# A change to a kernel

A Trainium2 kernel in raw Bass. Each change is traced through the code before it is run; then its result is given, and at the end why.

## The inputs

From the reference program:

~~~python
D_MODEL = 1024
BATCH = 1
SEQ = 256
DEPTH = 2
CTX_LEN = 256
GRID_W = 64
N_DIR = 2
N_BRANCH = 3
BRANCH_WIDTH = 512
RMS_EPS = 1e-6
NEG_INF = -1e30
RWKV_HEAD = 64
RWKV_HEADS = BRANCH_WIDTH // RWKV_HEAD
RWKV_DECAY_LORA = 64
RWKV_A_LORA = 64
RWKV_V_LORA = 32
RWKV_G_LORA = 128
RWKV_LNX_EPS = 64e-5
NA_HEAD = 64
NA_HEADS = BRANCH_WIDTH // NA_HEAD
NA_WIN_R = 8
NA_WIN_C = 16
NA_QC = 16
NA_BAND = NA_QC + NA_WIN_C
NA_NCB = GRID_W // NA_QC
MLSTM_HEADS = 4
MLSTM_DQK = 64
MLSTM_DV = BRANCH_WIDTH // MLSTM_HEADS
MLSTM_CHUNK = 64
GATE_CAP = 15.0
ROPE_ROT = MLSTM_DQK // 4
ROPE_BASE = 10000.0
N_EXPERTS = 64
TOP_K = 8
N_GROUPS = 8
TOPK_GROUPS = 4
D_EXPERT = 128
D_SHARED = 256
ROUTED_SCALE = 2.5
RWKV_COLS = 3 * BRANCH_WIDTH + N_DIR * RWKV_DECAY_LORA + N_DIR * RWKV_A_LORA + RWKV_G_LORA
NA_COLS = 3 * BRANCH_WIDTH
MLSTM_QK = MLSTM_HEADS * MLSTM_DQK
MLSTM_COLS = 2 * MLSTM_QK + 2 * BRANCH_WIDTH + 2 * N_DIR * MLSTM_HEADS
GATE_COLS = N_BRANCH * D_MODEL
~~~

The reference program's inputs, by name, type and shape:

~~~text
x: float32 [1, 256, 1024]
c: float32 [1, 1024]
ctx: float32 [1, 256, 1024]
c_ctx: float32 [1024]
w_ada: float32 [2, 1024, 6144]
b_ada: float32 [2, 6144]
norm1_g: float32 [2, 1024]
norm2_g: float32 [2, 1024]
w_in: float32 [2, 1024, 8080]
rw_mu: float32 [2, 1920]
rw_w0: float32 [2, 2, 512]
rw_w2: float32 [2, 2, 64, 512]
rw_a0: float32 [2, 2, 512]
rw_a2: float32 [2, 2, 64, 512]
rw_k_k: float32 [2, 512]
rw_k_a: float32 [2, 512]
rw_r_k: float32 [2, 8, 64]
rw_g2: float32 [2, 128, 512]
rw_lnx_g: float32 [2, 512]
rw_lnx_b: float32 [2, 512]
rw_v0: float32 [1, 512]
rw_v1: float32 [1, 512, 32]
rw_v2: float32 [1, 32, 512]
na_qn_g: float32 [2, 64]
na_kn_g: float32 [2, 64]
na_rpb: float32 [2, 8, 15, 31]
ml_i_bias: float32 [2, 2, 4]
ml_f_bias: float32 [2, 2, 4]
ml_norm_g: float32 [2, 512]
w_branch: float32 [2, 3, 512, 1024]
w_out: float32 [2, 1024, 1024]
moe_router: float32 [2, 1024, 64]
moe_bias: float32 [2, 64]
moe_w_gate: float32 [2, 64, 1024, 128]
moe_w_up: float32 [2, 64, 1024, 128]
moe_w_down: float32 [2, 64, 128, 1024]
sh_w_gate: float32 [2, 1024, 256]
sh_w_up: float32 [2, 1024, 256]
sh_w_down: float32 [2, 256, 1024]
~~~

## The kernel

This version passes the check below. Parts that the changes do not touch are left out, as marked.

~~~python
from contextlib import ExitStack
import numpy as np
import concourse.bass as bass
from concourse import mybir
F32 = mybir.dt.float32
U32 = mybir.dt.uint32
ALU = mybir.AluOpType
ACT = mybir.ActivationFunctionType
AX = mybir.AxisListType
P = 128
D = 1024
KD = D // P
SEQ = 256
# ... lines 14 to 17 left out
KC = C // P
GRID_W = 64
HD = 64
HEADS = C // HD
L = 64
# ... lines 23 to 28 left out
TOP_K = 8
GROUPS = 8
TOPK_GROUPS = 4
ROUTED_SCALE = 2.5
SLOTS = 128
HALF = SLOTS // 2
HEAVY = (40, 16)
BODIES = (1, 2)
NO_TOKEN = 1 << 20
RMS_EPS = 1e-6
LNX_EPS = 64e-5
GATE_CAP = 15.0
NEG = -1e30
DECAY = float(np.exp(-0.5))
LEVELS = (1, 2, 4, 8, 16, 32)
R_T, K_T, V_T, WD_T, AD_T, GD_T, GATE_T = 0, 4, 8, 12, 13, 14, 15
NQ_T, NK_T, MQ_T, MK_T, MO_T = 0, 4, 8, 10, 12
PAR = {}
def _par_layout():
    at = 0
    for name, n in (("n1", KD), ("n2", KD), ("bada", 6 * KD), ("mu", 15), ("w0", 2 * KC), ("a0", 2 * KC), ("kk", KC),
                    ("ka", KC), ("rk", KC), ("lg", KC), ("lb", KC), ("v0", KC), ("mg", KC), ("qn", 1), ("kn", 1),
                    ("ib", 1), ("fb", 1)):
        PAR[name] = (at, n)
        at += n
    return at
NPAR = _par_layout()
CST = {}
def _cst_layout():
    at = 0
    for name, n in (("ident", P), ("ones", P), ("blk", P), ("perm", P), ("cos", SEQ), ("sin", SEQ),
                    ("mra0", P), ("mra1", P), ("lev0", 6 * L), ("lev1", 6 * L), ("eye", L), ("reset", KC * L),
                    ("segres", T), ("eps", 4), ("sgn", 2), ("ecol", 1)):
        CST[name] = (at, n)
        at += n
    return at
NCST = _cst_layout()
NMLC = 2 * P + 8 * P
MV = P + 1
def constants():
    c = np.zeros((P, NCST), np.float32)
    def put(name, a):
        at, n = CST[name]
        c[:a.shape[0], at:at + n] = a.reshape(a.shape[0], n)
    put("ident", np.eye(P))
    put("ones", np.ones((P, P)))
    half = np.arange(P) // HD
    put("blk", (half[:, None] == half[None, :]).astype(np.float32))
    perm = np.zeros((P, P))
    cos, sin = np.zeros((P, SEQ)), np.zeros((P, SEQ))
    t = np.arange(SEQ)
    pos = np.stack([t // GRID_W, t % GRID_W]).astype(np.float32)
    inv = (np.float32(10000.0) ** (-np.arange(16, dtype=np.float32) / np.float32(16))).astype(np.float32)
    for p in range(P):
        axis, second, i = (p % HD) // 32, (p % 32) // 16, p % 16
        ang = (pos[axis] * inv[i]).astype(np.float32)
        cos[p], sin[p] = np.cos(ang), np.sin(ang)
        perm[p - 16 if second else p + 16, p] = 1.0 if second else -1.0
    put("perm", perm)
    put("cos", cos)
# ... lines 89 to 102 stand in the diff
    put("segres", np.broadcast_to((np.arange(T) % SEQ != 0).astype(np.float32), (P, T)))
    put("eps", np.broadcast_to(np.array([RMS_EPS, LNX_EPS, 0, 0], np.float32), (P, 4)))
    row = np.arange(P)[:, None]
    put("ecol", (row - (E_ROUTED - 1)).astype(np.float32))
    put("sgn", np.concatenate([np.where(row < 4, 1.0, -1.0), np.where(row < 4, 0.0, 1.0)], 1))
    m = np.zeros((P, NMLC), np.float32)
    key, query = np.arange(P)[:, None], np.arange(P)[None, :]
    for d in range(2):
        m[:, d * P:(d + 1) * P] = np.where(key <= query if d == 0 else key >= query, 0.0, NEG)
    for r in range(8):
        m[r, (2 + r) * P:(3 + r) * P] = 1.0
    return c, m
class Signal:
    def __init__(self, sem, base=0):
        self.sem = sem
        self.base = base
    def at(self, n):
        return self.base + n
    def advance(self, n):
        self.base += n
class Kit:
    def __init__(self, nc):
        self.nc, self.free, self.used, self.count = nc, [], [], 0
    def signals(self, *names, fresh=False):
        out = []
        for n in names:
            self.count += 1
            if fresh or not self.free:
                s = Signal(self.nc.alloc_semaphore(f"{n}_{self.count}"))
            else:
                s = self.free.pop(0)
            if not fresh:
                self.used.append(s)
            out.append(s)
        return out
    def end_stage(self):
        self.free += self.used
        self.used = []
    def cst(self, name, rows=P):
        at, n = CST[name]
        return self.cst_sb[0:rows, at:at + n]
    def par(self, l, name, rows=P):
        at, n = PAR[name]
        return self.par_sb[0:rows, l * NPAR + at:l * NPAR + at + n]
ADA_FIRST = 4
ADA_BLOCKS = [(l, b) for l in range(DEPTH) for b in range(12)][ADA_FIRST:]
def finish_modulation(dve, k, l, b, s, psT, turned_view):
    dve.tensor_tensor(k.mod[:, l, s, b * 4:(b + 1) * 4], turned_view, k.par(l, "bada")[:, b * 4:(b + 1) * 4], ALU.add)
def scale_modulation(dve, k, l, b):
    at, g = {2: (1, "n1"), 3: (1, "n1"), 8: (4, "n2"), 9: (4, "n2")}[b]
    for s in range(2):
        last = dve.scalar_tensor_tensor(
            out=k.mod[:, l, s, b * 4:(b + 1) * 4], in0=k.mod[:, l, s, b * 4:(b + 1) * 4], scalar=1.0,
            in1=k.par(l, g)[:, b * 4 - at * KD:(b + 1) * 4 - at * KD], op0=ALU.add, op1=ALU.mult)
    return last
def stage_modulation(nc, k):
    cst_in, silu, zeroed, block_done, row_out, turned, *ada_in = k.signals(
        "ada_cst_in", "ada_silu", "ada_zeroed", "ada_block", "ada_row", "ada_turned",
        *[f"ada_in{j}" for j in range(ADA_FIRST)])
    with ExitStack() as ctx:
# ... lines 163 to 165 left out
        row = ctx.enter_context(nc.sbuf_tensor("mod_row", [P, 512], F32))
# ... lines 167 to 170 left out
            def _(sp):
                sp.dma_start(cv[:], k.d_c).then_inc(cst_in.sem, 16)
                for j in range(ADA_FIRST):
                    sp.dma_start(ring[:, j], k.d_ada[0, j].rearrange("p (k n) -> p k n", k=KD)
                                 ).then_inc(ada_in[j].sem, 16)
                sp.dma_start(k.cst_sb[:], k.d_cst).then_inc(cst_in.sem, 16)
                sp.dma_start(k.par_sb[:], k.d_par).then_inc(cst_in.sem, 16)
            @block.scalar
            def _(act):
                act.wait_ge(cst_in.sem, cst_in.at(48))
                act.activation(sg[:], cv[:], ACT.Sigmoid).then_inc(silu.sem, 1)
                act.wait_ge(block_done.sem, block_done.at(1))
                act.activation(row[:], ps[:], ACT.Copy).then_inc(row_out.sem, 1)
            @block.tensor
            def _(pe):
                pe.wait_ge(silu.sem, silu.at(2))
                pe.wait_ge(zeroed.sem, zeroed.at(1))
                for j in range(ADA_FIRST):
                    pe.wait_ge(ada_in[j].sem, ada_in[j].at(16))
                for c in range(KD):
                    for j in range(ADA_FIRST):
                        last = pe.matmul(ps[32 * j:32 * j + 2], k.silu[:, c], ring[:, j, c], start=c == 0,
                                         stop=c == KD - 1)
                last.then_inc(block_done.sem, 1)
                pe.wait_ge(row_out.sem, row_out.at(1))
                for q in range(4):
                    last = pe.transpose(psT[:, q], row[:, q * P:(q + 1) * P], k.cst("ident"))
                last.then_inc(turned.sem, 1)
            @block.vector
            def _(dve):
                dve.memset(ps[:], 0.0).then_inc(zeroed.sem, 1)
                dve.wait_ge(silu.sem, silu.at(1))
                dve.tensor_tensor(k.silu[:], sg[:], cv[:], ALU.mult).then_inc(silu.sem, 1)
                dve.wait_ge(turned.sem, turned.at(1))
                for s in range(2):
                    for b in range(ADA_FIRST):
                        finish_modulation(dve, k, 0, b, s, psT, psT[:, :, 32 * b + s])
                dve.drain()
                for b in (2, 3):
                    scale_modulation(dve, k, 0, b)
# ... lines 211 to 226 left out
                def _(sp):
                    for c in range(KD):
                        sp.dma_start(x[:, c], x_source[:, c]).then_inc(x_in.sem, 16)
            if x_home is not None:
                @block.sync
                def _(sp):
                    sp.dma_start(x_home, x[:]).then_inc(x_saved.sem, 16)
                    sp.wait_ge(x_saved.sem, x_saved.at(16))
# ... lines 235 to 253 left out
            def _(dve):
                dve.wait_ge(root_done.sem, root_done.at(1))
                dve.reciprocal(rstd[:, t0:T], rstd[:, t0:T])
                dve.drain()
                for c in range(KD):
                    dve.tensor_tensor(tmp[:, c, t0:T], x[:, c, t0:T], rstd[:, t0:T], ALU.mult).then_inc(scaled.sem, 1)
            @block.tensor
            def _(pe):
                for c in range(KD):
                    pe.wait_ge(sq_done.sem, sq_done.at(c + 1))
                    last = pe.matmul(ps[:, 0:N], k.cst("ones"), tmp[:, c, t0:T], start=c == 0, stop=c == KD - 1)
                last.then_inc(sum_done.sem, 1)
# ... lines 266 to 271 left out
def stage_projection(nc, k, l, h, pr, pn, vna, vml):
# ... lines 273 to 279 left out
    with ExitStack() as ctx:
# ... lines 281 to 284 left out
        if NA:
            aring = ctx.enter_context(nc.sbuf_tensor("ada_ring2", [P, 3, KD, 512], F32))
            row = ctx.enter_context(nc.sbuf_tensor("mod_row2", [P, 2, P], F32))
# ... lines 288 to 352 left out
            def _(act):
                def row_out(a):
                    act.wait_ge(ada_done.sem, ada_done.at(a + 1))
                    if a >= 2:
                        act.wait_ge(ada_turned.sem, ada_turned.at(a - 1))
                    act.activation(row[:, a % 2], psA[:, 0:P], ACT.Copy).then_inc(ada_out.sem, 1)
                for n in range(4 * NBLK):
                    act.wait_ge(tile_done.sem, tile_done.at(n + 1))
                    if n < 36:
                        dst = (pr if n < 16 else pn if n < 32 else vna)[:, n % (16 if n < 32 else 4)]
                        act.activation(dst, ps[:, n % NB], ACT.Copy).then_inc(tile_out.sem, 1)
                    else:
                        act.activation(vml[:, n % 4, :, 0:P], ps[:, n % NB].rearrange("p (h v) -> p h v", h=ML_HEADS),
                                       ACT.Copy).then_inc(tile_out.sem, 1)
                    if NA and n % 2:
                        row_out(n // 2)
            @block.vector
            def _(dve):
                if NA:
                    dve.memset(psA[:], 0.0).then_inc(zeroed.sem, 1)
                for a, (ml, b) in enumerate(ada):
                    dve.wait_ge(ada_turned.sem, ada_turned.at(a + 1))
                    for s in range(2):
                        finish_modulation(dve, k, ml, b, s, psT, psT[:, s:P:32])
                    dve.drain()
                    if b in (2, 3, 8, 9):
                        scale_modulation(dve, k, ml, b)
                    dve.memset(k.scratch[:, 0:1], 0.0).then_inc(ada_mod.sem, 1)
# ... lines 381 to 419 left out
            def _(sp):
                sp.dma_start(bias[:], k.d_nab[l].rearrange("p (h q n) -> p h q n", h=HEADS, q=2)
                             ).then_inc(bias_in.sem, 16)
# ... lines 423 to 569 left out
def stage_mlstm(nc, k, l, pr, pn, vml):
# ... lines 571 to 580 left out
    with ExitStack() as ctx:
# ... lines 582 to 619 left out
        with nc.Block(no_gpsimd_drain=True) as block:
            @block.sync
            def _(sp):
                sp.dma_start(mc[:], k.d_mlc).then_inc(cst_in.sem, 16)
            @block.gpsimd
            def _(pool):
                for d in range(2):
                    pool.memset(w[:, d], 0.0)
                pool.memset(vml[:, :, :, P:MV], 1.0).then_inc(zeroed.sem, 1)
# ... lines 629 to 686 left out
            def _(dve):
# ... lines 688 to 709 left out
                dve.tensor_tensor(g[:], ig[:], b[:], ALU.subtract)
# ... lines 711 to 835 left out
def stage_rwkv_features(nc, k, l, pr, sg, aa, kk, ka, g):
# ... lines 837 to 845 left out
    with ExitStack() as ctx:
# ... lines 847 to 864 left out
        with nc.Block(no_gpsimd_drain=True) as block:
            @block.sync
            def _(sp):
                sp.dma_start(lw[:], k.d_lora[l]).then_inc(w_in.sem, 16)
                if l:
                    sp.dma_start(vf[:], k.d_vf).then_inc(vf_moved.sem, 16)
                else:
                    sp.wait_ge(shifted.sem, shifted.at(NT))
                    sp.dma_start(k.d_vf, pr[:, V_T:V_T + KC]).then_inc(vf_moved.sem, 16)
                    sp.wait_ge(vf_moved.sem, vf_moved.at(16))
            @block.scalar
            def _(act):
# ... lines 877 to 883 left out
                for n, (kind, d, c) in enumerate(jobs):
# ... lines 885 to 888 left out
                    elif kind == "a":
                        last = act.activation(aa[:, d, c], ps[:, n % 4], ACT.Sigmoid,
                                              bias=k.par(l, "a0")[:, d * KC + c:d * KC + c + 1])
                    elif kind == "g":
                        last = act.activation(g[:, c], ps[:, n % 4], ACT.Copy)
                    elif kind == "v1":
# ... lines 895 to 904 left out
            def _(dve):
                mu = k.par(l, "mu")
                dve.tensor_scalar(m1[:], mu, -1.0, 1.0, ALU.mult, ALU.add)
                dve.tensor_scalar(oka[:], k.par(l, "ka"), -1.0, 1.0, ALU.mult, ALU.add)
# ... lines 909 to 925 left out
                for c in range(KC):
                    dve.tensor_scalar(kk[:, c], pr[:, K_T + c], k.par(l, "kk")[:, c:c + 1], None, ALU.mult)
# ... lines 928 to 930 left out
                    dve.tensor_tensor(sq[:, c % 2], kk[:, c], kk[:, c], ALU.mult).then_inc(ksq_done.sem, 1)
                for c in range(KC):
                    dve.tensor_scalar(ka[:, c], pr[:, K_T + c], k.par(l, "ka")[:, c:c + 1], None, ALU.mult)
                    dve.tensor_scalar(pr[:, K_T + c], pr[:, K_T + c], oka[:, c:c + 1], None, ALU.mult)
                for c in range(KC):
# ... lines 936 to 940 left out
                    dve.tensor_tensor(kk[:, c], kk[:, c], root[:, c % 2], ALU.mult).then_inc(kk_done.sem, 1)
                if l:
                    dve.wait_ge(vf_moved.sem, vf_moved.at(16))
                    dve.wait_ge(lora_out.sem, lora_out.at(len(jobs)))
                    for c in range(KC):
                        dve.tensor_tensor(vf[:, c], vf[:, c], pr[:, V_T + c], ALU.subtract)
# ... lines 947 to 953 left out
            def _(pe):
                pe.wait_ge(w_in.sem, w_in.at(16))
                pe.wait_ge(act_done.sem, act_done.at(2))
                for n, (kind, d, c) in enumerate(jobs):
# ... lines 958 to 964 left out
                    elif kind == "g":
                        last = pe.matmul(o, g2[:, c * P:(c + 1) * P], pr[:, GD_T], start=True, stop=True)
                    elif kind == "v1":
# ... lines 968 to 984 left out
def stage_rwkv_scan(nc, k, l, pr, pn, sg, aa, kk, ka, y):
    names = ("gates", "exps", "feats", "mats", "turned", "masked", "parts", "tok", "cmask", "x", "xi", "nn", "nout",
             "rhs", "rhsout", "u", "uout", "sy", "yout", "state")
    per_step = dict(gates=1, exps=1, feats=1, mats=1, turned=1, masked=1, parts=1, tok=1, cmask=3, x=6, xi=6, nn=5,
                    nout=5, rhs=1, rhsout=1, u=1, uout=1, sy=1, yout=1, state=1)
    sem = [dict(zip(names, k.signals(*[f"scan{d}_{n}" for n in names]))) for d in range(2)]
    (waited,) = k.signals("scan_waited", fresh=True)
    NCH = SEQ // L
    with ExitStack() as ctx:
# ... lines 994 to 997 left out
        E = sb("E", [P, KC, L])
        R = sb("R", [P, KC, L])
        Z = sb("Z", [P, KC, L])
        vst = sb("vst", [P, KC, L])
        ex = sb("ex", [P, 4, KC, L])
        bb, kd, S2 = E, R, Z
        ra = [sb("ra", [P, KC, 2, L]),
              [pn[:, NK_T + d].rearrange("p (c a n) -> p c a n", c=KC, a=2) for d in range(2)]]
        hat = sb("hat", [P, KC, 3, L])
        pri = sb("pri", [P, KC, 3, L])
        M = sb("M", [P, 2, KC, P])
        at = sb("at", [P, KC, L])
# ... lines 1010 to 1022 left out
        psA = [ps[d][:, 0:2].rearrange("p b (h n) -> p b h n", n=P) for d in range(2)]
        psX = [half(d, 0, 0) for d in range(2)]
        psN = [half(d, 0, 1) for d in range(2)]
        psNT = [half(d, 1, 0) for d in range(2)]
        psR = [half(d, 3, 1) for d in range(2)]
        psBK = [[half(d, 2 + o, 0) for o in range(2)] for d in range(2)]
        psV = [[half(d, 2 + o, 1) for o in range(2)] for d in range(2)]
        psAV = [half(d, 2, 1) for d in range(2)]
        psU = [half(d, 2, 0) for d in range(2)]
        psS = [half(d, 2, 1) for d in range(2)]
        psY = [half(d, 3, 0) for d in range(2)]
        def columns(d, seg, i):
            return bass.ds(seg * SEQ + (i * L if d == 0 else (NCH - 1) * L - i * L), L)
        def w(eng, d, name, seg, i, n=1):
            s, m = sem[d][name], per_step[name]
            eng.wait_ge(s.sem, s.at(n) + (seg * NCH + i) * m)
        eye = k.cst("eye").unsqueeze(1).broadcast_to([P, KC, L])
        with nc.Block(no_gpsimd_drain=True) as block:
            @block.scalar
            def _(act):
                def exponentials(d, seg, i):
                    w(act, d, "gates", seg, i)
                    incl, excl, prime = (F, E, R) if d == 0 else (Z, R, E)
                    act.activation(wl[i % 2][d][:], F[d][:, :, L - 1], ACT.Exp, scale=-DECAY)
                    act.activation(ex[d][:, 0], incl[d][:], ACT.Exp, scale=-DECAY)
                    act.activation(ex[d][:, 1], excl[d][:], ACT.Exp, scale=-DECAY)
                    act.activation(ex[d][:, 2], incl[d][:], ACT.Exp, scale=DECAY)
                    act.activation(ex[d][:, 3], prime[d][:], ACT.Exp, scale=-DECAY).then_inc(sem[d]["exps"].sem, 1)
                def step(seg, i):
                    for d in range(2):
                        w(act, d, "masked", seg, i)
                        act.activation(at[d][0:HD], M[d][0:HD, 0, :, L:P], ACT.Copy)
                        act.activation(at[d][HD:P], M[d][HD:P, 1, :, L:P], ACT.Copy
                                       ).then_inc(sem[d]["parts"].sem, 1)
                    for m in range(1, 6):
                        for d in range(2):
                            w(act, d, "nn", seg, i, m)
                            if m < 5:
                                act.activation(N[d][:], psN[d], ACT.Copy)
                            act.activation(NT[d][:], psNT[d], ACT.Copy).then_inc(sem[d]["nout"].sem, 1)
                        if m == 1:
                            for d in range(2):
                                w(act, d, "turned", seg, i)
                                act.activation(bk[d][:, 0:HEADS:2], psBK[d][0], ACT.Copy)
                                act.activation(bk[d][:, 1:HEADS:2], psBK[d][1], ACT.Copy)
                                act.activation(uv[d][HD:P, 0:HEADS:2], psV[d][0][HD:P], ACT.Copy)
                                act.activation(uv[d][0:HD, 1:HEADS:2], psV[d][1][0:HD], ACT.Copy
                                               ).then_inc(sem[d]["tok"].sem, 1)
                        if m <= 2 and i + 1 < NCH:
                            exponentials(m - 1, seg, i + 1)
                    for d in range(2):
                        w(act, d, "u", seg, i)
                        act.activation(uv[d][0:HD, 0:HEADS:2], psU[d][0:HD], ACT.Copy)
                        act.activation(uv[d][HD:P, 1:HEADS:2], psU[d][HD:P], ACT.Copy).then_inc(sem[d]["uout"].sem, 1)
                    for d in range(2):
                        w(act, d, "sy", seg, i)
                        act.activation(y[:, d, :, columns(d, seg, i)], psY[d], ACT.Copy
                                       ).then_inc(sem[d]["yout"].sem, 1)
                with act.Fori(0, 2) as seg:
                    for d in range(2):
# ... lines 1083 to 1088 stand in the diff
                    dve.memset(S[d][:], 0.0).then_inc(sem[d]["state"].sem, 1)
                    dve.memset(k.scratch[:, d:d + 1], 0.0).then_inc(sem[d]["yout"].sem, 1)
                dve.drain()
                def cumulate(d, seg, i):
                    col = columns(d, seg, i)
                    dve.tensor_copy(sgs[d][:], sg[:, d, :, col])
                    dve.tensor_copy(vst[d][:], pr[:, V_T:V_T + KC, col])
                    dve.drain()
                    dve.tensor_tensor_scan(F[d][:].rearrange("p c n -> p (c n)"), k.cst("reset"),
                                           sgs[d][:].rearrange("p c n -> p (c n)"), 0.0, ALU.mult, ALU.add)
                    dve.drain()
                    dve.tensor_tensor(R[d][:], F[d][:, :, L - 1:L].broadcast_to([P, KC, L]), F[d][:], ALU.subtract)
# ... lines 1101 to 1123 stand in the diff
                        return dve.tensor_tensor(cm[d][:, first:end],
                                                 at[d][:].unsqueeze(1).broadcast_to([P, end - first, KC, L]),
                                                 lev.unsqueeze(2).broadcast_to([P, end - first, KC, L]), ALU.mult)
                    def correct(d, m):
                        w(dve, d, "x", seg, i, m + 1)
                        if m == 0:
                            dve.tensor_tensor(N[d][:], psR[d], eye, ALU.add).then_inc(sem[d]["xi"].sem, 1)
                        else:
                            dve.tensor_tensor(XI[d][:], psX[d], eye, ALU.add).then_inc(sem[d]["xi"].sem, 1)
                    for d in range(2):
                        w(dve, d, "mats", seg, i)
                        lev = k.cst(f"lev{d}").rearrange("p (m n) -> p m n", m=6)[:, 0:1]
                        for o in range(2):
                            r = o * HD
                            dve.tensor_tensor(cm[d][r:r + HD, 0], psA[d][r:r + HD, o, :, L:P],
                                              lev[r:r + HD].broadcast_to([HD, KC, L]), ALU.mult)
                        dve.drain()
                        dve.tensor_tensor(NT[d][:], cm[d][:, 0], eye, ALU.add).then_inc(sem[d]["cmask"].sem, 1)
                    for d in range(2):
                        for o in range(2):
                            last = dve.tensor_tensor(M[d][:, o], psA[d][:, o],
                                                     k.cst(f"mra{d}").unsqueeze(1).broadcast_to([P, KC, P]), ALU.mult)
                        last.then_inc(sem[d]["masked"].sem, 1)
                    for d in range(2):
                        correct(d, 0)
                        w(dve, d, "parts", seg, i)
                        levels(d, 1, 2).then_inc(sem[d]["cmask"].sem, 1)
                    for d in range(2):
                        correct(d, 1)
                        levels(d, 2, 6).then_inc(sem[d]["cmask"].sem, 1)
                    for m in range(1, 6):
                        for d in range(2):
                            if m > 1:
                                correct(d, m)
                        if i + 1 < NCH:
# ... lines 1159 to 1171 stand in the diff
                    for d in range(2):
                        w(dve, d, "sy", seg, i)
                        dve.tensor_tensor(S[d][:], S2[d][:], psS[d], ALU.add).then_inc(sem[d]["state"].sem, 1)
                    dve.drain()
                with dve.Fori(0, 2) as seg:
# ... lines 1177 to 1183 stand in the diff
            def _(pe):
                heads = [(h, h // 2, (h % 2) * HD) for h in range(HEADS)]
                def wp(d, name, seg, i, n=1):
                    w(pe, d, name, seg, i, n)
                    pe.sem_inc(waited.sem, 1)
                def step(seg, i):
                    for d in range(2):
                        w(pe, d, "feats", seg, i)
                        for h, hp, r in heads:
                            o = h % 2
                            last = pe.matmul(psA[d][:, o, hp], hat[d][r:r + HD, hp, o:o + 2].rearrange("p a n -> p (a n)"),
                                             ra[i % 2][d][r:r + HD, hp].rearrange("p a n -> p (a n)"), start=True, stop=True)
                        last.then_inc(sem[d]["mats"].sem, 1)
                    for m in range(6):
                        for d in range(2):
                            if m == 0:
                                wp(d, "yout", seg, i)
                                wp(d, "cmask", seg, i)
                            elif m > 1:
                                wp(d, "nout", seg, i, m - 1)
                                if m == 2:
                                    wp(d, "cmask", seg, i, 3)
                            else:
                                wp(d, "xi", seg, i, 1)
                                wp(d, "cmask", seg, i, 2)
                            for h, hp, r in heads:
                                last = pe.matmul((psX if m else psR)[d][r:r + HD, hp], cm[d][r:r + HD, m, hp],
                                                 N[d][r:r + HD, hp] if m else k.cst("eye")[r:r + HD],
                                                 start=True, stop=True)
                            last.then_inc(sem[d]["x"].sem, 1)
                        if m == 0:
                            continue
                        if m == 1:
                            for d in range(2):
                                wp(d, "state", seg, i)
                                for h, hp, r in heads:
                                    o = h % 2
                                    pe.transpose(psBK[d][o][:, hp],
                                                 pri[d][r:r + HD, hp, o:o + 2].rearrange("p a n -> p (a n)"),
                                                 k.cst("ident")[r:r + HD, r:r + HD])
                                for h, hp, r in heads:
                                    q = HD - r
                                    last = pe.matmul(psV[d][h % 2][q:q + HD, hp], vst[d][r:r + HD, hp],
                                                     k.cst("ident")[r:r + HD, r:r + HD], start=True, stop=True)
                                last.then_inc(sem[d]["turned"].sem, 1)
                        for d in range(2):
                            wp(d, "xi", seg, i, m + 1)
                            for h, hp, r in heads:
                                if m < 5:
                                    pe.matmul(psN[d][r:r + HD, hp], NT[d][r:r + HD, hp], XI[d][r:r + HD, hp],
                                              start=True, stop=True)
                                last = pe.matmul(psNT[d][r:r + HD, hp], XI[d][r:r + HD, hp], NT[d][r:r + HD, hp],
                                                 start=True, stop=True)
                            last.then_inc(sem[d]["nn"].sem, 1)
                    for d in range(2):
                        wp(d, "tok", seg, i)
                        for h, hp, r in heads:
                            q = HD - r
                            pe.matmul(psR[d][r:r + HD, hp], ra[i % 2][d][r:r + HD, hp, 1], S[d][r:r + HD, hp],
                                      start=True, stop=True)
                            last = pe.matmul(psAV[d][r:r + HD, hp], M[d][q:q + HD, h % 2, hp, L:P], uv[d][q:q + HD, h],
# ... lines 1245 to 1253 left out
                    for d in range(2):
# ... lines 1255 to 1257 left out
                        for h, hp, r in heads:
                            pe.matmul(psY[d][r:r + HD, hp], S[d][r:r + HD, hp], ra[i % 2][d][r:r + HD, hp, 0],
# ... lines 1260 to 1264 left out
                with pe.Fori(0, 2) as seg:
                    for i in range(NCH):
                        step(seg, i)
        for d in range(2):
            for n in names:
                sem[d][n].advance(per_step[n] * 2 * NCH + (n in ("state", "yout")))
def stage_rwkv_readout(nc, k, l, pr, aa, ka, g, y):
# ... lines 1272 to 1276 left out
    with ExitStack() as ctx:
# ... lines 1278 to 1283 left out
        with nc.Block(no_gpsimd_drain=True) as block:
            @block.gpsimd
            def _(pool):
                for c in range(KC):
                    pool.tensor_tensor(t1[:, c], aa[:, 0, c, t0:T], aa[:, 1, c, t0:T], ALU.add).then_inc(both_a.sem, 1)
            @block.vector
            def _(dve):
# ... lines 1291 to 1296 left out
                for c in range(KC):
                    dve.wait_ge(both_a.sem, both_a.at(c + 1))
                    dve.tensor_tensor(t1[:, c], t1[:, c], ka[:, c, t0:T], ALU.mult)
                    dve.drain()
                    dve.scalar_tensor_tensor(out=t1[:, c], in0=pr[:, K_T + c, t0:T], scalar=2.0, in1=t1[:, c],
                                             op0=ALU.mult, op1=ALU.add)
                    dve.drain()
                    dve.scalar_tensor_tensor(out=bon[:, c], in0=t1[:, c], scalar=k.par(l, "rk")[:, c:c + 1],
                                             in1=pr[:, R_T + c, t0:T], op0=ALU.mult, op1=ALU.mult).then_inc(bon_in.sem, 1)
# ... lines 1306 to 1310 left out
                for c in range(KC):
# ... lines 1312 to 1315 left out
                    dve.tensor_tensor(pr[:, R_T + c, t0:T], y[:, 0, c, t0:T], g[:, c, t0:T], ALU.mult
                                      ).then_inc(out_done.sem, 1)
            @block.scalar
            def _(act):
                for c in range(KC):
                    act.wait_ge(cen.sem, cen.at(c + 1))
                    act.activation(sq[:, c], y[:, 0, c, t0:T], ACT.Square).then_inc(sq_done.sem, 1)
                for c in range(KC):
                    act.wait_ge(var_ps.sem, var_ps.at(c + 1))
                    act.activation(root[:, c], psV[:, c, 0:N], ACT.Ln, scale=1.0 / HD, bias=k.cst("eps")[:, 1:2]
                                   ).then_inc(logged.sem, 1)
                for c in range(KC):
                    act.wait_ge(logged.sem, logged.at(c + 1))
                    act.activation(root[:, c], root[:, c], ACT.Exp, scale=-0.5).then_inc(root_done.sem, 1)
                for c in range(KC):
                    act.wait_ge(scaled.sem, scaled.at(c + 1))
                    act.activation(y[:, 0, c, t0:T], y[:, 0, c, t0:T], ACT.Identity, scale=k.par(l, "lg")[:, c:c + 1],
                                   bias=k.par(l, "lb")[:, c:c + 1]).then_inc(affine.sem, 1)
            @block.tensor
            def _(pe):
                for c in range(KC):
                    pe.wait_ge(y_sum.sem, y_sum.at(c + 1))
                    if c >= 2:
                        pe.wait_ge(cen.sem, cen.at(c - 1))
                    pe.matmul(psM[:, c % 2, 0:N], k.cst("blk"), y[:, 0, c, t0:T], start=True, stop=True
                              ).then_inc(mean_ps.sem, 1)
                for c in range(KC):
                    pe.wait_ge(sq_done.sem, sq_done.at(c + 1))
                    pe.matmul(psV[:, c, 0:N], k.cst("blk"), sq[:, c], start=True, stop=True).then_inc(var_ps.sem, 1)
                for c in range(KC):
                    pe.wait_ge(bon_in.sem, bon_in.at(c + 1))
                    if c >= 2:
                        pe.wait_ge(bon_out.sem, bon_out.at(c - 1))
                    pe.matmul(psB[:, c % 2, 0:N], k.cst("blk"), bon[:, c], start=True, stop=True
                              ).then_inc(bon_ps.sem, 1)
# ... lines 1351 to 1353 left out
def stage_merge(nc, k, l, pr, pn, x, h, t0, x_source):
# ... lines 1355 to 1360 left out
    with ExitStack() as ctx:
# ... lines 1362 to 1368 left out
        branch = (lambda c: pr[:, R_T + c, t0:T], lambda c: pn[:, NQ_T + c, t0:T], lambda c: pn[:, MO_T + c, t0:T])
        with nc.Block(no_gpsimd_drain=True) as block:
            @block.sync
            def _(sp):
                def load(j, i):
                    sp.dma_start(ring[:, j], k.d_mg[l, bass.ds(i * 2 + j, 1)].rearrange(
                        "a p (k n) -> p (a k) n", n=P)).then_inc(ring_in[j].sem, 16)
                sp.dma_start(h[:, :, t0:T], k.d_h[:, :, t0:T]).then_inc(hx_in.sem, 16)
                load(0, 0)
                load(1, 0)
                sp.dma_start(wo[:], k.d_wo[l]).then_inc(wo_in.sem, 16)
                sp.dma_start(x[:, :, t0:T], x_source[:, :, t0:T]).then_inc(wo_in.sem, 16)
                with sp.Fori(1, KD // 2) as i:
                    for j in range(2):
                        sp.wait_ge(y_done.sem, y_done.at(3 * (j - 1)) + i * 6)
                        load(j, i)
            @block.gpsimd
            def _(pool):
                pool.memset(k.scratch[:, 0:1], 0.0).then_inc(y_used.sem, 1)
            @block.tensor
            def _(pe):
                pe.wait_ge(hx_in.sem, hx_in.at(16))
                with pe.Fori(0, KD // 2) as i:
# ... lines 1392 to 1414 left out
            def _(act):
                with act.Fori(0, KD // 2) as i:
                    for j in range(2):
                        act.wait_ge(y_used.sem, y_used.at(1 + j) + i * 2)
                        for b in range(3):
                            act.wait_ge(g_done.sem, g_done.at(3 * j + b + 1) + i * 6)
                            act.activation(gate[:, b, 0:N], psG[:, b, 0:N], ACT.Sigmoid).then_inc(g_out.sem, 1)
            @block.vector
            def _(dve):
                with dve.Fori(0, KD // 2) as i:
# ... lines 1425 to 1448 left out
def stage_dispatch(nc, k, l, x, h, t0, gj, passes, perm):
    N = T - t0
    NTT = N // P
    NE, GS = E_ROUTED, E_ROUTED // GROUPS
# ... lines 1453 to 1458 left out
    with ExitStack() as ctx:
# ... lines 1460 to 1475 left out
        one = sb("one", [NE, N])
# ... lines 1477 to 1489 left out
        col = sb("col", [NE, NE])
# ... lines 1491 to 1504 left out
        with nc.Block() as block:
            @block.sync
            def _(sp):
                sp.dma_start(wr[:], k.d_rt[l].rearrange("p (c n) -> p c n", n=NE)).then_inc(w_in.sem, 16)
                sp.dma_start(sw[:], k.d_moe[l, E_ROUTED:E_ALL].rearrange("a p (c n) -> p a c n", n=P)
                             ).then_inc(sw_in.sem, 16)
                sp.wait_ge(tab_set.sem, tab_set.at(1))
                sp.dma_start(k.d_tab.rearrange("(p n) o -> p (n o)", p=P), fill[:]).then_inc(tab_free.sem, 16)
                for tt in range(NTT):
                    sp.wait_ge(ht_out.sem, ht_out.at(2 * (tt + 1)))
                    sp.dma_start(k.d_ht[tt * P:(tt + 1) * P], ht[:, tt % 2].rearrange("p c n -> p (c n)")
                                 ).then_inc(ht_moved.sem, 16)
                    sp.wait_ge(ht_moved.sem, ht_moved.at(16 * (tt + 1)))
            @block.gpsimd
            def _(pool):
                pool.memset(fill[:], NO_TOKEN).then_inc(tab_set.sem, 1)
                pool.iota(ids[:], [[P * TOP_K, NTT], [1, TOP_K]], base=0, channel_multiplier=TOP_K).then_inc(tok_ids.sem, 1)
                pool.iota(col_i[:], [[1, NE]], base=0, channel_multiplier=0).then_inc(tok_ids.sem, 1)
                pool.wait_ge(tok_ids.sem, tok_ids.at(2))
                pool.wait_ge(tab_free.sem, tab_free.at(16))
                pool.wait_ge(placed.sem, placed.at(1))
                for tt in range(NTT):
                    for j in range(8):
                        m = tt * 8 + j
                        pool.indirect_dma_start(k.d_tab, bass.IndirectOffsetOnAxis(ap=addr[:, m:m + 1], axis=0),
                                                ids[:, tt, j:j + 1], None).then_inc(scattered.sem, 16)
                pool.wait_ge(scattered.sem, scattered.at(16 * 8 * NTT))
# ... lines 1532 to 1584 left out
            def _(act):
                act.wait_ge(s_ps.sem, s_ps.at(1))
                act.activation(sc[:], psS, ACT.Sigmoid).then_inc(s_out.sem, 1)
                for tt in range(NTT):
                    for q in range(2):
                        act.wait_ge(ht_ps.sem, ht_ps.at(2 * tt + q + 1))
                        if tt >= 2:
                            act.wait_ge(ht_moved.sem, ht_moved.at(16 * (tt - 1)))
                        act.activation(ht[:, tt % 2, q * 4:q * 4 + 4], psH[:, q], ACT.Copy).then_inc(ht_out.sem, 1)
                for j in range(2):
                    act.wait_ge(gu_done.sem, gu_done.at(j + 1))
                    act.activation(sg[:, j, 0:N], psG[:, 0, 0:N], ACT.Sigmoid).then_inc(sig_done.sem, 1)
            @block.vector
            def _(dve):
# ... lines 1599 to 1601 left out
                dve.tensor_copy(col[:], col_i[:])
# ... lines 1603 to 1654 left out
                dve.tensor_scalar(key[:], rank[:, N - 1:N], float(NE), k.cst("ecol", NE), ALU.mult, ALU.subtract)
# ... lines 1656 to 1669 left out
                dve.tensor_scalar(oh[:], col[:], pos[:, 0:1], None, ALU.is_equal).then_inc(placedT.sem, 1)
# ... lines 1671 to 1716 left out
def expert_units(l):
# ... lines 1718 to 1720 left out
    for u in range(hb + pb):
        pair = (u + 1) * pb // (hb + pb) > u * pb // (hb + pb)
        units.append((pair, sum(x[0] == pair for x in units), e))
        e += 1 + pair
    return heavy, pairs, hb, pb, units
def stage_experts(nc, k, l, t0, passes, perm):
# ... lines 1727 to 1736 left out
    (tab_in, tok_done, ix_done, dst_done, waited, turned, xt_out, gu_done, sig_done, act_done, flipped, flip_out, y_done,
     out0, out1, ready) = sg_[RING + 6:]
    with ExitStack() as ctx:
# ... lines 1740 to 1758 left out
        with nc.Block() as block:
            def loops(eng):
                return eng.value_load(passes[0:1, 0:1], min_val=1, max_val=T // SLOTS)
# ... lines 1762 to 1770 left out
            def _(sp):
                R = loops(sp)
                sp.wait_ge(ready.sem, 1)
                with sp.Fori(0, R) as r, sp.Fori(0, NB) as i:
                    for u in range(UN):
                        for n, at in enumerate(places(i, u)):
                            e = UNITS[u][2] + n
                            which = sp.value_load(perm[0:1, bass.ds(at, 1)], min_val=0, max_val=E_ROUTED - 1)
                            sp.wait_ge(y_done.sem, n_at(r, i, user[e - RING]) + 1 + (UN if e >= RING else 0))
                            sp.dma_start(ring[:, e % RING], k.d_moe[l, bass.ds(which, 1)].rearrange(
                                "a p (c n) -> p (a c) n", n=P)).then_inc(w_in[e % RING].sem, 16)
            @block.gpsimd
            def _(pool):
# ... lines 1784 to 1797 left out
                R = loops(pool)
                with pool.Fori(0, R) as r:
                    def gather(i, u):
                        pool.wait_ge(turned.sem, n_at(r, i, u) + 1)
                        pool.sem_inc(waited.sem, 1)
                        pool.tensor_copy(ix[:, u % AHEAD:u % AHEAD + 1], tok[:, column(i, u)]).then_inc(ix_done.sem, 1)
                        pool.wait_ge(ix_done.sem, n_at(r, i, u) + 1)
                        pool.sem_inc(waited.sem, 1)
# ... lines 1806 to 1808 left out
                    def scatter(i, u):
                        pool.wait_ge(out0.sem, n_at(r, i, u) + 2)
                        pool.wait_ge(out1.sem, n_at(r, i, u) + 2)
                        pool.sem_inc(waited.sem, 1)
                        pool.tensor_copy(dst[:, u % 2:u % 2 + 1], tab[:, column(i, u)]).then_inc(dst_done.sem, 1)
                        pool.wait_ge(dst_done.sem, n_at(r, i, u) + 1)
                        pool.sem_inc(waited.sem, 1)
                        scatter_rows(u % 2)
                    def ahead(i, last):
                        for u in range(UN):
                            if u + AHEAD < UN:
                                gather(i, u + AHEAD)
                            elif not last:
# ... lines 1822 to 1832 left out
                    if NB > 1:
                        with pool.Fori(0, NB - 1) as i:
# ... lines 1835 to 1838 left out
                pool.sem_inc(ready.sem, 1)
            @block.tensor
            def _(pe):
                R = loops(pe)
                with pe.Fori(0, R) as r, pe.Fori(0, NB) as i:
# ... lines 1844 to 1888 left out
            def _(act):
                R = loops(act)
                with act.Fori(0, R) as r, act.Fori(0, NB) as i:
# ... lines 1892 to 1914 left out
            def _(dve):
                R = loops(dve)
                with dve.Fori(0, R) as r:
                    dve.wait_ge(tab_in.sem, r * 48 + 48)
                    dve.tensor_scalar(tok[:], tab[:], 3, None, ALU.logical_shift_right).then_inc(tok_done.sem, 1)
                    with dve.Fori(0, NB) as i:
# ... lines 1921 to 1955 left out
            def _(sp):
                for m in range(NL):
                    if m >= SL:
                        sp.wait_ge(summed.sem, summed.at(PER * (m - SL + 1)))
                    sp.dma_start(yg[:, m % SL], d_y[m // (NL // NTT), m % (NL // NTT)]).then_inc(y_in[m % SL].sem, 16)
                if l == DEPTH - 1:
                    sp.wait_ge(x_done.sem, x_done.at(NTT))
                    sp.dma_start(k.d_out, x[:, :, CTX:T]).then_inc(out_done.sem, 16)
                    sp.wait_ge(out_done.sem, out_done.at(16))
# ... lines 1965 to 1994 left out
            def _(pe):
                for tt in range(NTT):
                    pe.wait_ge(summed.sem, summed.at(8 * (tt + 1)))
                    if tt >= 2:
                        pe.wait_ge(x_done.sem, x_done.at(tt - 1))
                    for c in range(KD):
                        last = pe.transpose(ps[:, tt % 2, c], acc[:, tt % 2, c * P:(c + 1) * P], k.cst("ident"))
                    last.then_inc(turned.sem, 1)
# ... lines 2003 to 2006 left out
def hybrid_backbone_kernel(nc, d):
# ... lines 2008 to 2017 left out
    with ExitStack() as top:
# ... lines 2019 to 2029 left out
        for l in range(DEPTH):
            t0 = 0 if l < DEPTH - 1 else CTX
            with ExitStack() as lay:
# ... lines 2033 to 2045 left out
                with ExitStack() as rw:
# ... lines 2047 to 2049 left out
                    aa = big("aa", [P, 2, KC, T])
                    kk = big("kkn", [P, KC, T])
                    ka = big("kka", [P, KC, T])
                    g = big("gg", [P, KC, T])
                    stage_rwkv_features(nc, k, l, pr, sg, aa, kk, ka, g)
                    k.end_stage()
                    stage_rwkv_scan(nc, k, l, pr, pn, sg, aa, kk, ka, sg)
                    k.end_stage()
                    stage_rwkv_readout(nc, k, l, pr, aa, ka, g, sg)
# ... lines 2059 to 2074 left out
def layout(i):
    f = np.float32
# ... lines 2077 to 2082 left out
    xin = np.concatenate([a["ctx"][0], a["x"][0]], 0)
# ... lines 2084 to 2088 left out
    r, kk, v, lora, nq, nk_, nv, mq, mk, mv, mo, gates = [w[:, :, o[j]:o[j + 1]] for j in range(12)]
    gt = np.zeros((DEPTH, D, P), f)
    gt[:, :, 0:8], gt[:, :, 32:40] = gates[:, :, 0:8], gates[:, :, 8:16]
    blocks = [r, kk, v, np.concatenate([lora, gt], -1), nq, nk_, np.concatenate([mq, mk], -1), mo, nv, mv]
# ... lines 2093 to 2096 left out
    out["mg"] = np.concatenate([g3, b3], -1)
# ... lines 2098 to 2108 left out
    out["par"] = np.concatenate(par, 1)
# ... lines 2110 to 2119 left out
    row, col = t // GRID_W, t % GRID_W
    cs = np.clip(col - NA_WIN_C // 2, 0, GRID_W - NA_WIN_C)
    inside = (col[None, :] >= cs[:, None]) & (col[None, :] < cs[:, None] + NA_WIN_C)
    ri = row[None, :] - row[:, None] + NA_WIN_R - 1
    ci = np.clip(col[None, :] - col[:, None] + NA_WIN_C - 1, 0, 2 * NA_WIN_C - 2)
# ... lines 2125 to 2127 left out
    rt = np.concatenate([a["moe_router"].reshape(DEPTH, KD, P, E_ROUTED).transpose(0, 2, 1, 3).reshape(DEPTH, P, -1),
# ... lines 2129 to 2131 left out
    for j, (rn, sn) in enumerate((("moe_w_gate", "sh_w_gate"), ("moe_w_up", "sh_w_up"))):
        sh = a[sn].reshape(DEPTH, D, 2, P).transpose(0, 2, 1, 3)
        full = np.concatenate([a[rn], sh], 1)
        moe[..., j * D:(j + 1) * D] = full.reshape(DEPTH, E_ALL, KD, P, P).transpose(0, 1, 3, 2, 4).reshape(
            DEPTH, E_ALL, P, D)
    moe[..., 2 * D:] = np.concatenate([a["moe_w_down"], a["sh_w_down"].reshape(DEPTH, 2, P, D)], 1)
# ... lines 2138 to 2152 left out
~~~

## The check

Each version is built for the chip and then run in the instruction-level simulator with its race detector on. The run must end, and the outputs must be finite and agree with the reference within bounds. A version can fail by a data race, a semaphore race, a deadlock, NaN or inf, wrong values, a read of memory that it has not written, or a refusal by the build. The simulator fills memory that was never written with NaN and refuses most reads of bytes that still belong to an earlier tile. The race detector takes semaphore waits and drains, with what follows from them, as order. Queue order serves between TensorE's matmuls and transposes, except in the row-tile case below; on another engine it does not order a compute instruction's write after an earlier compute instruction's read, whatever the distance. It also counts as data races, when nothing orders them, two engines on one PSUM bank and 32-partition quadrant, reads included; two matmuls from different row tiles of one tiling mode into one bank and quadrant; and two Pool instructions in which different Q7 cores both read or both write the same 16 partitions, the cores being counted from each operand's start partition. A wait on an engine's compute instruction covers its earlier compute instructions. Most reads of SBUF or PSUM bytes last written under another tensor's name are refused, padding included.

## Change 1, to the kernel above

~~~diff
--- before.py
+++ after.py
@@ -89,14 +89,14 @@
     put("sin", sin)
     s = np.arange(P) % L
     q = np.arange(L)
-    put("mra0", np.concatenate([s[:, None] <= q, s[:, None] < q], 1).astype(np.float32))
-    put("mra1", np.concatenate([s[:, None] >= q, s[:, None] > q], 1).astype(np.float32))
+    put("mra0", np.concatenate([1.0 * (s[:, None] <= q), -1.0 * (s[:, None] < q)], 1).astype(np.float32))
+    put("mra1", np.concatenate([1.0 * (s[:, None] >= q), -1.0 * (s[:, None] > q)], 1).astype(np.float32))
     for d in range(2):
         lev = []
         for m in LEVELS:
             same = (s[:, None] // (2 * m)) == (q[None, :] // (2 * m))
             first_s, first_q = (s[:, None] // m) % 2 == 0, (q[None, :] // m) % 2 == 0
-            lev.append(same & (first_s & ~first_q if d == 0 else ~first_s & first_q))
+            lev.append((-1.0 if m == 1 else 1.0) * (same & (first_s & ~first_q if d == 0 else ~first_s & first_q)))
         put(f"lev{d}", np.stack(lev, 1).astype(np.float32))
     put("eye", (s[:, None] == q[None, :]).astype(np.float32))
     put("reset", np.broadcast_to((np.arange(KC * L) % L != 0).astype(np.float32), (P, KC * L)))
@@ -1083,6 +1083,29 @@
                         exponentials(d, seg, 0)
                     for i in range(NCH):
                         step(seg, i)
+            def operands(eng, d, seg, i):
+                col = columns(d, seg, i)
+                o_ra = ra[i % 2][d]
+                w(eng, d, "exps", seg, i)
+                eng.sem_inc(waited.sem, 1)
+                eng.tensor_tensor(bb[d][:], kk[:, :, col], aa[:, d, :, col], ALU.mult)
+                eng.tensor_tensor(kd[d][:], ka[:, :, col], aa[:, d, :, col], ALU.mult)
+                eng.drain()
+                eng.tensor_tensor(kd[d][:], kd[d][:], pr[:, K_T:K_T + KC, col], ALU.add)
+                eng.tensor_tensor(o_ra[:, :, 0], pr[:, R_T:R_T + KC, col], ex[d][:, 0], ALU.mult)
+                eng.tensor_tensor(o_ra[:, :, 1], kk[:, :, col], ex[d][:, 1], ALU.mult)
+                eng.drain()
+                for o, e in ((hat, 2), (pri, 3)):
+                    eng.tensor_tensor(o[d][:, :, 0], bb[d][:], ex[d][:, e], ALU.mult)
+                    eng.tensor_tensor(o[d][:, :, 1], kd[d][:], ex[d][:, e], ALU.mult)
+                    last = eng.tensor_tensor(o[d][:, :, 2], bb[d][:], ex[d][:, e], ALU.mult)
+                last.then_inc(sem[d]["feats"].sem, 1)
+            @block.gpsimd
+            def _(pool):
+                with pool.Fori(0, 2) as seg:
+                    for i in range(1, NCH):
+                        for d in range(2):
+                            operands(pool, d, seg, i)
             @block.vector
             def _(dve):
                 for d in range(2):
@@ -1101,23 +1124,6 @@
                     dve.tensor_tensor(E[d][:], F[d][:], sgs[d][:], ALU.subtract)
                     dve.drain()
                     dve.tensor_tensor(Z[d][:], R[d][:], sgs[d][:], ALU.add).then_inc(sem[d]["gates"].sem, 1)
-                def operands(d, seg, i):
-                    col = columns(d, seg, i)
-                    o_ra = ra[i % 2][d]
-                    w(dve, d, "exps", seg, i)
-                    dve.tensor_tensor(bb[d][:], kk[:, :, col], aa[:, d, :, col], ALU.mult)
-                    dve.tensor_tensor(kd[d][:], ka[:, :, col], aa[:, d, :, col], ALU.mult)
-                    dve.drain()
-                    dve.tensor_tensor(kd[d][:], kd[d][:], pr[:, K_T:K_T + KC, col], ALU.add)
-                    dve.tensor_tensor(o_ra[:, :, 0], pr[:, R_T:R_T + KC, col], ex[d][:, 0], ALU.mult)
-                    dve.scalar_tensor_tensor(out=o_ra[:, :, 1], in0=kk[:, :, col], scalar=-1.0,
-                                             in1=ex[d][:, 1], op0=ALU.mult, op1=ALU.mult)
-                    dve.drain()
-                    for o, e in ((hat, 2), (pri, 3)):
-                        dve.tensor_tensor(o[d][:, :, 0], bb[d][:], ex[d][:, e], ALU.mult)
-                        dve.tensor_tensor(o[d][:, :, 1], kd[d][:], ex[d][:, e], ALU.mult)
-                        last = dve.tensor_tensor(o[d][HD:P, :, 2], bb[d][HD:P], ex[d][HD:P, e], ALU.mult)
-                    last.then_inc(sem[d]["feats"].sem, 1)
                 def step(seg, i):
                     def levels(d, first, end):
                         lev = k.cst(f"lev{d}").rearrange("p (m n) -> p m n", m=6)[:, first:end]
@@ -1159,13 +1165,14 @@
                             if m <= 2:
                                 w(dve, m - 1, "turned", seg, i)
                                 cumulate(m - 1, seg, i + 1)
-                            elif m <= 4:
-                                operands(m - 3, seg, i + 1)
                     for d in range(2):
                         w(dve, d, "rhs", seg, i)
                         dve.tensor_copy(rhs[d][:], psR[d])
                         dve.drain()
-                        dve.tensor_tensor(rhs[d][:], rhs[d][:], psAV[d], ALU.add).then_inc(sem[d]["rhsout"].sem, 1)
+                        dve.tensor_tensor(rhs[d][:], psAV[d], rhs[d][:], ALU.subtract).then_inc(sem[d]["rhsout"].sem, 1)
+                        if i + 1 < NCH:
+                            w(dve, d, "exps", seg, i + 1)
+                            dve.sem_inc(waited.sem, 1)
                         dve.tensor_tensor(S2[d][:], S[d][:], wl[i % 2][d][:].unsqueeze(2).broadcast_to([P, KC, L]),
                                           ALU.mult)
                     dve.drain()
@@ -1177,7 +1184,7 @@
                     for d in range(2):
                         cumulate(d, seg, 0)
                     for d in range(2):
-                        operands(d, seg, 0)
+                        operands(dve, d, seg, 0)
                     for i in range(NCH):
                         step(seg, i)
             @block.tensor
~~~

### Trace

1. The diff, hunk by hunk.
- `mra0`/`mra1`: the second half (columns L:P) becomes -1 where it was 1. `lev{d}`: level `m == 1` becomes -1. Shapes and offsets are unchanged.
- `operands` becomes engine-generic. A Pool block runs it for i = 1..3, both d, both segments. It touches `bb`=E, `kd`=R, `ra[i % 2]`, `hat`, `pri`, `ex`, and semaphores `exps`, `feats`, `waited`.
- Inside it, `o_ra[:, :, 1]` loses its -1, and block 2 of `hat`/`pri` is written on all 128 partitions.
- The DVE copy of `operands` and its calls at m = 3, 4 go away.
- `rhs` becomes `psAV - rhs`, and a DVE wait on `exps` of i + 1 stands before the `S2` write.
- DVE calls `operands(dve, d, seg, 0)` for i = 0 only.

2. Signs. Before, `ra` block 1 was -kk·ex; now it is +kk·ex, so `psA[..., L:P]` is negated. `M` multiplies by the negated mask, so `M[..., L:P]` is as before. `cm[:, 0]` comes directly from `psA` through `lev[:, 0:1]`, which is the m = 1 level and now negative, so it is unchanged too. Levels 1 to 5 come from `at`, a copy of the corrected `M`, and their masks stay positive. Nothing is negated twice.

3. The state term is `pe.matmul(psR..., ra[i % 2][d][..., 1], S...)`, now negated. `psAV` uses `M[..., L:P]`, unchanged. Old: psR + psAV. New: psAV - (-psR). The order of operands `(psAV[d], rhs[d][:], ALU.subtract)` gives in0 - in1. One input is PSUM and one SBUF, within the limit of one PSUM tensor input. `psY` uses `ra` block 0, which keeps its sign. The lines between the two matmul groups are left out, but `M` and `uv` carry the old values into them.

4. Pool legality. Every Pool operand is SBUF (`kk`, `ka`, `aa`, `pr`, `ex`, E, R, `ra`, `hat`, `pri`); the Trainium skill bars GpSimd from PSUM. `ra[1]` is a view of `pn[:, NK_T + d]`, also SBUF. Could different Q7 cores share partitions? The old third op used `[HD:P]`; the new one spans P, so every Pool operand starts at partition 0 and core k keeps partitions 16k..16k+15. Rows 0:64 of block 2 are extra: PE reads `o:o + 2` with r = 0 only for o = 0, so blocks 0 and 1. No stale value is introduced.

5. RAW within Pool. `bb` and `kd` are written, then `drain()`, then `kd` is updated, then `drain()`, then `hat`/`pri` read both. The `ra` writes read only `pr`, `kk`, `ex`. The increment of `feats` sits on the last op and covers the earlier ones.

6. Pool start for (d, seg 0, i = 1): it waits `exps` at base + 1 + 1. ACT issues `exponentials(m - 1, seg, 1)` in step 0 after `nn` 1 for both d and after `turned` for both d. E and R were read by ACT under that same `exps`, so the Pool writes into them are ordered. DVE's reads of R and writes of E precede `gates`, on the Z op, which ACT waited.

7. Do the Pool writes overtake PE reads? `hat` for step 0 is read by the `psA` matmuls and `pri` by the transposes before `turned`; both precede `exps` of 1 through ACT's waits. `ra[1]` at i = 1 has no earlier reader in seg 0. At i = 2, `ra[0]` was read throughout step 0; `exps` 2 follows `turned` of step 1, and PE completes in program order, so step 0 is finished. At i = 3, `ra[1]` was last read in step 1, and `turned` of step 2 closes it. In seg 1, i = 1, step 3's reads of `ra[1]` precede `turned` of (1, 0).

8. The reverse direction: who overwrites what Pool reads? DVE `cumulate(d, seg, i + 1)` rewrites E and R in step i after `w(dve, m - 1, "turned", seg, i)`. `turned` follows PE's wait on `feats` of step i, hence Pool's last op. ACT rewrites `ex` after `gates` of i + 1, later still. At the segment change, `cumulate(d, 1, 0)` and DVE's `operands` follow both `sy` waits of (0, 3). These follow PE's `feats` waits, so Pool's step 3 writes and PE's reads of `hat` and `pri` are done. `kk`, `ka`, `aa` and the `R_T` and `K_T` tiles of `pr` that Pool reads have no writer in the printed scan; `y` aliases `sg`, which Pool never reads.

9. `feats` now has two incrementing engines. For one d, seg 0: DVE gives 1, Pool 2, 3, 4; seg 1: DVE 5, Pool 6, 7, 8. Could Pool's 2 precede DVE's 1? Pool needs `exps` 1, which needs `turned` of step 0, which needs `feats` 1. Could DVE's 5 precede Pool's 4? DVE has waited `sy` of step 3, after PE's `feats` 4. The order is total and the sum is 8, matching `per_step * 2 * NCH`. `waited` gains increments from Pool and DVE, but the printed scan has no wait on it.

10. The waits removed with DVE's `operands` were `exps` of i + 1, which protected three things on DVE. First, `S2` is Z, read by ACT as `incl` for d = 1; the new `w(dve, d, "exps", seg, i + 1)` stands before that write. Second, `wl[i % 2]` is read at step i; DVE waited `exps` i in step i - 1, or in `operands(dve, d, seg, 0)` for i = 0. Third, `cumulate` for i + 2 overwrites F, read by ACT; the step i wait covers it. At i = 3 there is no new wait, but Z was last read under `exps` 3, waited in step 2.

11. The drains removed with it. Which DVE pairs leaned on them? `sgs` is read by the Z op and next written in the following step's `cumulate`; the drain after `tensor_copy(rhs...)` and the end-of-loop drain lie between. `S2` after Z's write is ordered by `gates` to `exps` to DVE, and by the `rhs` drain. `S` is rewritten after `dve.drain()`. XI and `cm` have PE readers, and the `x` and `mats` waits cover those. DVE's i = 0 reads of E and R are followed by `cumulate` of 1 after `turned` of 0.

12. PSUM. Pool touches none. Earlier `feats` could let PE start `psA` of i + 1 sooner, but PE's queue holds all of step i first. The `uout` wait that would also cover ACT's last `psNT` read lies in left-out lines; ACT issues `uout` after that read, and the final products need `uv`.

13. Deadlock. DVE's new wait in step i needs ACT's exponentials, which need `gates` that DVE issued at m = 1, 2 of the same step, and PE's `turned` and `nn` 1, 2. None needs `rhsout` of step i. Pool waits only on `exps`; PE waits on Pool only at the next step's `feats`. No cycle forms.

14. Weighing: the signs cancel at all three uses, and both directions of each moved access are ordered. The riskiest new access is Pool's write of `hat`/`pri` for i + 1 during step i; ACT's `w(act, d, "turned", seg, i)` before `exponentials` closes it. The `S2` write is closed by the added `exps` wait. What remains is the builder's acceptance of Pool operands at loop-register offsets; `pool.tensor_copy(ix..., tok[:, column(i, u)])` is the nearest printed form, with `column` left out. The forecast is a pass.

Verdict before the run: it passes the check (chance of passing: 88 in 100).

### Result

The version passed the check. It also gave the right result on a Trainium2 chip.

## Why change 1 passed

A near version failed with a data race:

~~~text
RaceCondition: Serialization hazard (Pool instruction with Q7 core 4 reading SBUF partitions 64-79 then Pool instruction with Q7 core 0 reading SBUF partitions 64-79): the earlier instruction is Pool instruction #15 and engine Pool is only synchronized with Pool instructions through #13 when the current instruction issues; two Q7 cores both reading, or both writing, the same 16 SBUF partitions at the same time can corrupt data and hang the Pool engine (seen on trn2 hardware). Make the Pool engine wait for the earlier instruction's completion before it issues the current one.
Earlier instruction:
[cut]
~~~

From that version to this one:

~~~diff
--- before.py
+++ after.py
@@ -1099,5 +1099,5 @@
                     eng.tensor_tensor(o[d][:, :, 0], bb[d][:], ex[d][:, e], ALU.mult)
                     eng.tensor_tensor(o[d][:, :, 1], kd[d][:], ex[d][:, e], ALU.mult)
-                    last = eng.tensor_tensor(o[d][HD:P, :, 2], bb[d][HD:P], ex[d][HD:P, e], ALU.mult)
+                    last = eng.tensor_tensor(o[d][:, :, 2], bb[d][:], ex[d][:, e], ALU.mult)
                 last.then_inc(sem[d]["feats"].sem, 1)
             @block.gpsimd
~~~

The easiest place to break was the third product of `operands` once it moved to Pool. The near version kept the old Vector form, `o[d][HD:P, :, 2]` from `bb[d][HD:P]` and `ex[d][HD:P, e]`. Those operands start at partition 64, and the Q7 cores are counted from the operand's start partition, so core 0 serves partitions 64-79. In the neighbouring Pool instructions, whose operands start at 0, core 4 serves them.

The message gives exactly this pair: "Q7 core 4 reading SBUF partitions 64-79 then Pool instruction with Q7 core 0 reading SBUF partitions 64-79", with no Pool wait between. The part shown identifies the earlier instruction only by its number, so the pair is likely a full-width product, such as the `kd[d][:]` one, followed by the half-height product.

This version writes `last = eng.tensor_tensor(o[d][:, :, 2], bb[d][:], ex[d][:, e], ALU.mult)`. Every operand of the block then starts at partition 0, and each core keeps its own 16 partitions. The rule is stated in the check and repeated in the message.

The extra rows are harmless: for r = 0 the PE reads only blocks 0 and 1 through `o:o + 2`.

The remaining order holds through `exps` before Pool's writes, `feats` before PE's reads, and the new DVE wait on `exps` before `S2`, which is Z.

The trace in hindsight. Step 4 decided it: it asked whether Q7 cores could share partitions and closed on the full-height third product, the very line that separates the two versions.

Step 11 has a false detail: "`sgs` is read by the Z op and next written in the following step's `cumulate`; the drain after `tensor_copy(rhs...)` and the end-of-loop drain lie between". From `cumulate(d, seg, 0)` to `cumulate(d, seg, 1)` in step 0 neither of those drains intervenes; the drains after the `cm` writes do, as do the `turned` waits.

The count of 8 `feats` increments per direction recounts correctly.

Step 12 rested on left-out lines for `uout`. Step 14 left open the builder's acceptance of Pool operands at loop offsets; the passing run settles it.

To carry over. When elementwise work moves from the Vector engine to Pool, check the start partition of every operand: a half-height operand starting at 64 beside full-height ones, both read or both written, puts two Q7 cores on the same 16 partitions unless a wait or an explicit drain on Pool stands between them.
